# A change to a kernel

A Trainium2 kernel in Tile for eight cores. Each change is traced through the code before it is run; then its result is given, and at the end why.

## The inputs

From the reference program:

~~~python
D_MODEL = 1024
BATCH = 1
SEQ = 2048
DEPTH = 1
D_MIX = D_MODEL
D_SSM = D_MIX // 2
D_ATTN = D_MIX - D_SSM
SSM_P = 16
SSM_G = D_SSM // SSM_P
SSM_N = 64
HEAD_DIM = 64
N_HEADS = D_ATTN // HEAD_DIM
D_IN = D_SSM + 3 * D_ATTN + N_HEADS
D_FF = 4 * D_MODEL
Q_BLOCK = 128
EPS = 1e-6
DT_MIN = 1e-3
DT_MAX = 1e-1
kernel_name = "hybrid_s5_fox_parallel_heads"
_drawn_inputs = setup_float32
def setup_float32(seed: int = 0) -> dict:
    key = jax.random.key(0)
    ks = jax.random.split(key, 22)
    f32 = jnp.float32
    nrm = lambda k, s: jax.random.normal(k, s, f32)
    x = nrm(ks[0], (BATCH, SEQ, D_MODEL))
    ln1_g = 1.0 + 0.02 * nrm(ks[1], (DEPTH, D_MODEL))
    w_in = nrm(ks[2], (DEPTH, D_MODEL, D_IN)) * D_MODEL ** -0.5
    gate_scale = jnp.concatenate([jnp.ones((D_IN - N_HEADS,), f32), jnp.full((N_HEADS,), 0.1, f32)])
    w_in = w_in * gate_scale
    ssm_log_dt = jax.random.uniform(ks[3], (DEPTH, SSM_G), f32, math.log(DT_MIN), math.log(DT_MAX))
    ssm_lambda_re = -0.5 + 0.01 * nrm(ks[4], (DEPTH, SSM_G, SSM_N))
    ssm_lambda_im = jnp.broadcast_to(jnp.pi * jnp.arange(SSM_N, dtype=f32), (DEPTH, SSM_G, SSM_N))
    b_scale = (2.0 * SSM_P) ** -0.5
    ssm_b_re = nrm(ks[5], (DEPTH, SSM_G, SSM_N, SSM_P)) * b_scale
    ssm_b_im = nrm(ks[6], (DEPTH, SSM_G, SSM_N, SSM_P)) * b_scale
    c_scale = (2.0 * SSM_N) ** -0.5
    ssm_c_re = nrm(ks[7], (DEPTH, SSM_G, SSM_P, SSM_N)) * c_scale
    ssm_c_im = nrm(ks[8], (DEPTH, SSM_G, SSM_P, SSM_N)) * c_scale
    ssm_d = nrm(ks[9], (DEPTH, D_SSM))
    glu_w = nrm(ks[10], (DEPTH, D_SSM, D_SSM)) * D_SSM ** -0.5
    glu_b = 0.01 * nrm(ks[11], (DEPTH, D_SSM))
    fgate_b = 4.0 + 0.5 * nrm(ks[12], (DEPTH, N_HEADS))
    gn_ssm_g = 1.0 + 0.02 * nrm(ks[13], (DEPTH, D_SSM))
    gn_attn_g = 1.0 + 0.02 * nrm(ks[14], (DEPTH, D_ATTN))
    w_out = nrm(ks[15], (DEPTH, D_MIX, D_MODEL)) * D_MIX ** -0.5
    ln2_g = 1.0 + 0.02 * nrm(ks[16], (DEPTH, D_MODEL))
    w_up = nrm(ks[17], (DEPTH, D_MODEL, D_FF)) * D_MODEL ** -0.5
    w_down = nrm(ks[18], (DEPTH, D_FF, D_MODEL)) * D_FF ** -0.5
    final_g = 1.0 + 0.02 * nrm(ks[19], (D_MODEL,))
    return {"x": x, "ln1_g": ln1_g, "w_in": w_in, "ssm_log_dt": ssm_log_dt,
            "ssm_lambda_re": ssm_lambda_re, "ssm_lambda_im": ssm_lambda_im,
            "ssm_b_re": ssm_b_re, "ssm_b_im": ssm_b_im, "ssm_c_re": ssm_c_re, "ssm_c_im": ssm_c_im,
            "ssm_d": ssm_d, "glu_w": glu_w, "glu_b": glu_b, "fgate_b": fgate_b,
            "gn_ssm_g": gn_ssm_g, "gn_attn_g": gn_attn_g, "w_out": w_out, "ln2_g": ln2_g,
            "w_up": w_up, "w_down": w_down, "final_g": final_g}
def setup_float32(seed=0):
    import zlib
    import numpy as np
    out = dict(_drawn_inputs(seed))
    spreads = {}
    factors = {'ssm_lambda_re': 200.0,
     'glu_b': 8.0,
     'gn_ssm_g': 68.468,
     'gn_attn_g': 75.968,
     'ln2_g': 13.915,
     'final_g': 23.619,
     'ssm_log_dt': 31.192,
     'ssm_lambda_im': 27.64,
     'ssm_b_re': 38.056,
     'ssm_b_im': 38.016,
     'ssm_c_re': 38.048,
     'ssm_c_im': 37.976}
    for name, (base, spread) in spreads.items():
        noise = np.random.default_rng([zlib.crc32(name.encode()), seed]).standard_normal(out[name].shape)
        drawn = base * np.exp(spread * noise) if base else spread * noise
        out[name] = __import__('jax').numpy.asarray(drawn.astype(out[name].dtype))
    for name, factor in factors.items():
        out[name] = (out[name] * factor).astype(out[name].dtype)
    return out
def setup_inputs():
    return {k: jnp.asarray(v).astype(jnp.bfloat16) for k, v in setup_float32(0).items()}
~~~

## The kernel

This version passes the check below.

~~~python
import math
import struct
import concourse.bass as bass
import concourse.tile as tile
from concourse import mybir
dt = mybir.dt
BF = dt.bfloat16
F32 = dt.float32
AF = mybir.ActivationFunctionType
OP = mybir.AluOpType
AX = mybir.AxisListType
G8 = [list(range(8))]
EPS = 1e-6
MAGIC = 12582912.0
NEG = -1e30
def input_shard_spec():
    ax = ("core_a", "core_b", "hbm")
    return {
        "ssm_log_dt": (None, ax),
        "ssm_lambda_re": (None, ax, None),
        "ssm_lambda_im": (None, ax, None),
        "ssm_b_re": (None, ax, None, None),
        "ssm_b_im": (None, ax, None, None),
        "ssm_c_re": (None, ax, None, None),
        "ssm_c_im": (None, ax, None, None),
        "ssm_d": (None, ax),
    }
def kernel(tc, ins, outs):
    nc = tc.nc
    out = outs[0]
    V, S, P, T = nc.vector, nc.scalar, nc.gpsimd, nc.tensor
    pid = nc.sync.partition_id()
    import contextlib
    with contextlib.ExitStack() as es:
        cst = es.enter_context(tc.sbuf_pool(name="cst", bufs=1))
        wk = es.enter_context(tc.sbuf_pool(name="wk", bufs=2))
        psA = es.enter_context(tc.psum_pool(name="psA", bufs=4))
        psB = es.enter_context(tc.psum_pool(name="psB", bufs=2))
        psC = es.enter_context(tc.psum_pool(name="psC", bufs=2))
        r1 = es.enter_context(tc.sbuf_pool(name="r1", bufs=1))
        r2 = es.enter_context(tc.sbuf_pool(name="r2", bufs=1))
        r3 = es.enter_context(tc.sbuf_pool(name="r3", bufs=1))
        r4 = es.enter_context(tc.sbuf_pool(name="r4", bufs=1))
        r5 = es.enter_context(tc.sbuf_pool(name="r5", bufs=1))
        r6 = es.enter_context(tc.sbuf_pool(name="r6", bufs=1))
        r7 = es.enter_context(tc.sbuf_pool(name="r7", bufs=1))
        dr = es.enter_context(tc.tile_pool(name="dr", bufs=1, space=bass.MemoryType.DRAM))
        place = {}
        for pool, names in ((r1, [("win", 32896)]),
                            (r2, [("qks", 4096), ("qkr", 4096), ("vs", 4096), ("vv", 4096)]),
                            (r3, [("tph", 4096), ("rnc", 4096), ("uv1", 2048), ("uv2", 2048), ("uo1", 2304), ("uo2", 2304)]),
                            (r4, [("COS", 2048), ("SIN", 2048), ("U", 2048), ("t3", 2080), ("t4", 2080), ("VT0", 1024),
                                  ("VT1", 1024), ("Tt", 1024), ("Oa0", 1152), ("Oa1", 1152)]),
                            (r5, [("us", 2048), ("ur", 2048), ("ug", 2048), ("Vt0", 1024), ("Vt1", 1024), ("Zp", 1920), ("cin", 384),
                                  ("xT", 4096), ("lf", 64)]),
                            (r6, [("wout", 16384)]),
                            (r7, [("QT", 4096), ("KT", 4096), ("Va", 2080), ("glu", 4096), ("gnb", 2048)])):
            off = 0
            for n, b in names:
                place[n] = (pool, off)
                off += b
        def C(name, shape, d=F32):
            if name in place:
                pool, off = place[name]
                return pool.tile(shape, d, name=name, offset=off)
            return cst.tile(shape, d, name=name)
        tags = {"junk": ("row", 3), "xn": ("row", 3), "x2": ("row", 3), "yo": ("row", 3),
                "z1": ("f512", 2), "tpr": ("f512", 2), "sst": ("f512", 2), "z2": ("f512", 2), "y2": ("f512", 2), "th": ("f512", 2), "ys": ("f512", 2),
                 "at": ("at", 1), "gT": ("ge", 1), "yn": ("yn", 2), "ge": ("ge", 1)}
        def W(name, shape, d=F32, bufs=None):
            if name in tags:
                tg, nb = tags[name]
                return wk.tile(shape, d, name=name, tag=tg, bufs=nb)
            kw = {} if bufs is None else {"bufs": bufs}
            return wk.tile(shape, d, name=name, **kw)
        xo = C("xo", [128, 2, 1024], BF)
        xsrc = ins["x"][0].rearrange("(h c r) d -> c h r d", h=2, r=8)
        for h in range(2):
            nc.sync.dma_start(out=xo[:, h, :], in_=xsrc[:, h, bass.ds(pid, 1), :])
        pv8 = C("pv8", [16, 2, 64], BF)
        S.dma_start(out=pv8[0:8].rearrange("k j n -> k (j n)"), in_=ins["ln1_g"][0].rearrange("(k p) -> k p", p=128))
        lamin = C("lamin", [8, 2, 64], BF)
        S.dma_start(out=lamin[0:4], in_=ins["ssm_lambda_re"][0].unsqueeze(1).to_broadcast([4, 2, 64]))
        S.dma_start(out=lamin[4:8], in_=ins["ssm_lambda_im"][0].unsqueeze(1).to_broadcast([4, 2, 64]))
        dtb = C("dtb", [128, 4], BF)
        S.dma_start(out=dtb[:], in_=ins["ssm_log_dt"][0].partition_broadcast(128))
        fb = C("fb", [128, 8], BF)
        P.dma_start(out=fb[:], in_=ins["fgate_b"][0].partition_broadcast(128))
        drow = C("drow", [4, 8, 16], BF)
        P.dma_start(out=drow[:], in_=ins["ssm_d"][0].rearrange("(g p) -> g p", p=16).unsqueeze(1).to_broadcast([4, 8, 16]))
        win = C("win", [128, 8, 2056], BF)
        wsrc = ins["w_in"][0].rearrange("(k p) c -> p k c", p=128)
        bP = C("bP", [128, 4, 16], BF)
        bQ = C("bQ", [128, 4, 16], BF)
        cin = C("cin", [64, 3, 64], BF)
        bre = ins["ssm_b_re"][0].rearrange("g n p -> n g p")
        bim = ins["ssm_b_im"][0].rearrange("g n p -> n g p")
        cre = ins["ssm_c_re"][0].rearrange("g p n -> (g p) n")
        cim = ins["ssm_c_im"][0].rearrange("g p n -> (g p) n")
        nc.sync.dma_start(out=win[:, :, 2048:2056], in_=wsrc[:, :, 2048:2056])
        nc.sync.dma_start(out=win[:, :, 1024:1536], in_=wsrc[:, :, 1024:1536])
        nc.sync.dma_start(out=bP[0:64], in_=bre)
        nc.sync.dma_start(out=bP[64:128], in_=bim)
        nc.sync.dma_start(out=bQ[0:64], in_=bim)
        nc.sync.dma_start(out=bQ[64:128], in_=bre)
        P.dma_start(out=cin[:, 0, :], in_=cre)
        P.dma_start(out=cin[:, 2, :], in_=cre)
        P.dma_start(out=cin[:, 1, :], in_=cim)
        for c0 in (512, 0, 1536):
            nc.sync.dma_start(out=win[:, :, c0:c0 + 512], in_=wsrc[:, :, c0:c0 + 512])
        ident = C("ident", [128, 128], BF)
        V.memset(ident[:], 0.0)
        P.affine_select(out=ident[:], in_=ident[:], compare_op=OP.not_equal, fill=1.0, base=0,
                        pattern=[[-1, 128]], channel_multiplier=1)
        mhalf = C("mhalf", [128, 1])
        V.memset(mhalf[:], -0.5)
        tq = C("tq", [128, 8, 16])
        P.iota(tq[:], pattern=[[1, 8], [8, 16]], base=0, channel_multiplier=0, allow_small_or_imprecise_dtypes=True)
        jio = C("jio", [128, 17])
        P.iota(jio[:, 0:9], pattern=[[1, 9]], base=0, channel_multiplier=0, allow_small_or_imprecise_dtypes=True)
        P.iota(jio[:, 9:17], pattern=[[-1, 8]], base=7, channel_multiplier=0, allow_small_or_imprecise_dtypes=True)
        cio = C("cio", [128, 256])
        P.iota(cio[:], pattern=[[1, 256]], base=0, channel_multiplier=0, allow_small_or_imprecise_dtypes=True)
        ustr = C("ustr", [128, 128])
        V.memset(ustr[:], 1.0)
        P.affine_select(out=ustr[:], in_=ustr[:], compare_op=OP.is_gt, fill=0.0, base=0,
                        pattern=[[1, 128]], channel_multiplier=-1)
        ones32 = C("ones32", [128, 128])
        V.memset(ones32[:], 1.0)
        two = C("two", [1, 128], BF)
        V.memset(two[:], 2.0)
        sgn = C("sgn", [128, 1])
        V.memset(sgn[0:64], -1.0)
        V.memset(sgn[64:128], 1.0)
        nsgn = C("nsgn", [128, 1])
        V.memset(nsgn[0:64], 1.0)
        V.memset(nsgn[64:128], -1.0)
        tpr = W("tpr", [128, 128])
        V.tensor_tensor(tpr[:], tq[:].rearrange("p r c -> p (r c)"), ident[:], op=OP.mult)
        tp1 = C("tp1", [128, 1])
        V.reduce_sum(tp1[:], tpr[:], axis=AX.X)
        cmS = C("cmS", [128, 8, 16], BF)
        V.tensor_scalar(cmS[:], tq[:], tp1[:], NEG, op0=OP.is_gt, op1=OP.mult)
        cmT = C("cmT", [128, 8, 16], BF)
        V.tensor_scalar(cmT[:], tq[:], tp1[:], NEG, op0=OP.is_lt, op1=OP.mult)
        QT = C("QT", [128, 2, 8, 8, 16], BF)
        KT = C("KT", [128, 2, 8, 8, 16], BF)
        Va = C("Va", [128, 16, 65], BF)
        V.memset(Va[:, :, 64:65], 1.0)
        Zp = C("Zp", [128, 4, 240], BF)
        V.memset(Zp[:], 0.0)
        qkr = C("qkr", [128, 8, 2, 128], BF)
        vv = C("vv", [128, 2048], BF)
        vTr = vv[0:64].rearrange("p (r h c) -> p r h c", r=8, h=2)
        vTb = vv[64:128].rearrange("p (h n r c) -> p h n r c", h=2, n=8, r=8)
        ur = C("ur", [128, 8, 2, 64], BF)
        lfa = C("lfa", [128, 8, 2])
        gs = [C("gs%d" % h, [128, 8, 64], BF) for h in range(2)]
        ay = [C("ay%d" % h, [128, 8, 64], BF) for h in range(2)]
        def flat(t):
            return t.rearrange("p r h c -> p r (h c)")
        ccm = es.enter_context(contextlib.ExitStack())
        cc = ccm.enter_context(tc.collective(
            replica_groups=G8, sems=9,
            shared_outs=[qkr[0:64], qkr[64:128], vTr, ur[:], lfa[:], gs[0][:], gs[1][:], ay[0][:], ay[1][:]]))
        sems = list(cc.sems)
        def rstd_of(ss, n, eps, tag):
            r = W("rs" + tag, [128, 1])
            P.tensor_scalar(r[:], ss[:], 1.0 / n, eps, op0=OP.mult, op1=OP.add)
            P.tensor_tensor(r[:], r[:], mhalf[:], op=OP.pow)
            return r
        ENG = mybir.EngineType
        man = tc.manual_schedule(engines={ENG.PE, ENG.Activation, ENG.Pool})
        man.__enter__()
        man2 = tc.manual_schedule(engines={ENG.DVE})
        man2.__enter__()
        ones2 = struct.unpack("<f", b"\x80\x3f\x80\x3f")[0]
        def fill(t, v):
            P.memset(t.rearrange("p h n r c -> p (h n r c)").bitcast(F32), v)
        sss = []
        for h in range(2):
            junk = W("junk", [128, 1024], BF)
            ss = W("ss", [128, 1])
            S.activation(junk[:], xo[:, h, :], AF.Square, accum_out=ss[:])
            sss.append(ss)
        warm = psC.tile([128, 512], F32, name="warm", tag="c")
        zf = Zp[:].rearrange("p g c -> p (g c)")
        def warmup(n):
            for _ in range(n):
                T.matmul(warm[:], zf[:, 0:128], zf[:, 0:512], start=True, stop=True, skip_group_check=True)
        warmup(7)
        g1p = psB.tile([128, 8], BF, name="g1p", tag="b")
        T.transpose(g1p[:], pv8[0:8].rearrange("k j n -> k (j n)"), ident[0:8, 0:8])
        lamp = psB.tile([128, 8], BF, name="lamp", tag="b")
        T.transpose(lamp[:], lamin[:].rearrange("g j n -> g (j n)"), ident[0:8, 0:8])
        g1c = C("g1c", [128, 8])
        V.tensor_copy(g1c[:], g1p[:])
        lam = C("lam", [128, 8])
        V.tensor_copy(lam[:], lamp[:])
        lre, lim = lam[:, 0:4], lam[:, 4:8]
        dtt = C("dtt", [128, 4])
        S.activation(dtt[:], dtb[:], AF.Exp)
        alp = C("alp", [128, 4])
        V.tensor_tensor(alp[:], lre, dtt[:], op=OP.mult)
        trn = C("trn", [128, 4])
        V.tensor_tensor(trn[:], lim, dtt[:], op=OP.mult)
        V.tensor_scalar(trn[:], trn[:], 1.0 / (2.0 * math.pi), None, op0=OP.mult)
        def bj(a, n):
            return a.unsqueeze(2).to_broadcast([128, 4, n])
        def jb(a, n):
            return a.unsqueeze(1).to_broadcast([128, 4, n])
        f8 = C("f8", [128, 4])
        V.tensor_scalar(f8[:], trn[:], 8.0, None, op0=OP.mult)
        f8r = C("f8r", [128, 4])
        V.tensor_scalar(f8r[:], f8[:], MAGIC, MAGIC, op0=OP.add, op1=OP.subtract)
        V.tensor_tensor(f8[:], f8[:], f8r[:], op=OP.subtract)
        mag = C("mag", [128, 4, 17])
        V.tensor_tensor(mag[:], bj(alp[:], 17), jb(jio[:], 17), op=OP.mult)
        S.activation(mag[:], mag[:], AF.Exp)
        xT = C("xT", [128, 8, 2, 128], BF)
        xns = []
        for h in range(2):
            r = rstd_of(sss[h], 1024.0, EPS, "x")
            xn = W("xn", [128, 1024], BF)
            V.tensor_scalar(xn[:], xo[:, h, :], r[:], None, op0=OP.mult)
            xns.append(xn)
        tph = C("tph", [128, 4, 256])
        P.tensor_tensor(tph[:], bj(f8[:], 256), jb(cio[:], 256), op=OP.mult)
        ph = C("ph", [128, 4, 17])
        V.tensor_tensor(ph[:], bj(trn[:], 17), jb(jio[:], 17), op=OP.mult)
        warmup(6)
        for h in range(2):
            pt = psB.tile([128, 8, 128], BF, name="ptx", tag="b")
            for k in range(8):
                T.transpose(pt[:, k, :], xns[h][:, 128 * k:128 * k + 128], ident[:])
            V.tensor_tensor(xT[:, :, h, :], pt[:], g1c[:].unsqueeze(2).to_broadcast([128, 8, 128]), op=OP.mult)
        dps = psB.tile([128, 4], BF, name="dps", tag="b")
        T.transpose(dps[:], drow[:].rearrange("g j p -> g (j p)"), ident[0:4, 0:4])
        dcf = C("dcf", [128, 4])
        V.tensor_copy(dcf[:], dps[:])
        cps = psB.tile([128, 2, 64], BF, name="cps", tag="b")
        for j in range(2):
            T.transpose(cps[:, j, :], cin[:, j:j + 2, :].rearrange("q a n -> q (a n)"), ident[0:64, 0:64])
        cPQ = C("cPQ", [128, 2, 4, 16])
        V.tensor_copy(cPQ[:].rearrange("q j g p -> q j (g p)"), cps[:])
        lf = C("lf", [128, 8, 2])
        fp = psB.tile([128, 2, 8], F32, name="fp", tag="b")
        for h in range(2):
            for k in range(8):
                T.matmul(fp[:, h, :], xT[:, k, h, :], win[:, k, 2048:2056], start=(k == 0), stop=(k == 7))
        warmup(3)
        SC = 6.2831850
        def angles(E, x, n, tag):
            rn = C("rn" + tag, [128, 4, n])
            return rn, [lambda: E.tensor_scalar(rn[:], x, MAGIC, MAGIC, op0=OP.add, op1=OP.subtract),
                        lambda: E.tensor_tensor(x, x, rn[:], op=OP.subtract),
                        lambda: E.tensor_scalar(rn[:], x, 0.25, 0.25, op0=OP.is_gt, op1=OP.subtract),
                        lambda: E.tensor_tensor(rn[:], x, rn[:], op=OP.subtract)]
        aim = C("aim", [128, 4, 17])
        are = C("are", [128, 4, 17])
        rnj, steps = angles(V, ph[:], 17, "j")
        for f in steps:
            f()
        S.activation(aim[:], ph[:], AF.Sin, scale=SC)
        S.activation(are[:], rnj[:], AF.Sin, scale=SC)
        fl = W("fl", [128, 2, 8])
        V.tensor_tensor(fl[:], fp[:], fb[:].unsqueeze(1).to_broadcast([128, 2, 8]), op=OP.add)
        nf = W("nf", [128, 2, 8])
        V.tensor_scalar(nf[:], fl[:], -1.0, None, op0=OP.mult)
        V.tensor_tensor(nf[:], nf[:], fl[:], op=OP.min)
        V.tensor_scalar(fl[:], fl[:], 0.0, None, op0=OP.min)
        SIN = C("SIN", [128, 4, 256], BF)
        COS = C("COS", [128, 4, 256], BF)
        fill(KT[64:96], 0.0)
        fill(QT[64:96], ones2)
        fill(KT[96:98], ones2)
        S.activation(nf[:], nf[:], AF.Exp)
        den = C("den", [128, 4])
        t1 = C("t1", [128, 4])
        V.tensor_tensor(den[:], lre, lre, op=OP.mult)
        V.tensor_tensor(t1[:], lim, lim, op=OP.mult)
        V.tensor_tensor(den[:], den[:], t1[:], op=OP.add)
        V.reciprocal(den[:], den[:])
        V.tensor_tensor(aim[:], aim[:], mag[:], op=OP.mult)
        V.tensor_tensor(are[:], are[:], mag[:], op=OP.mult)
        rho = C("rho", [128, 4])
        V.tensor_copy(rho[:], mag[:, :, 8])
        V.tensor_scalar(nf[:], nf[:], 1.0, None, op0=OP.add)
        S.activation(nf[:], nf[:], AF.Ln)
        nr = C("nr", [128, 4])
        V.tensor_scalar(nr[:], are[:, :, 1], 1.0, None, op0=OP.subtract)
        sre = C("sre", [128, 4])
        sim = C("sim", [128, 4])
        V.tensor_tensor(sre[:], nr[:], lre, op=OP.mult)
        V.tensor_tensor(t1[:], aim[:, :, 1], lim, op=OP.mult)
        V.tensor_tensor(sre[:], sre[:], t1[:], op=OP.add)
        V.tensor_tensor(sre[:], sre[:], den[:], op=OP.mult)
        t2 = C("t2", [128, 4])
        V.tensor_tensor(sim[:], aim[:, :, 1], lre, op=OP.mult)
        V.tensor_tensor(t2[:], nr[:], lim, op=OP.mult)
        V.tensor_tensor(sim[:], sim[:], t2[:], op=OP.subtract)
        V.tensor_tensor(sim[:], sim[:], den[:], op=OP.mult)
        Bb = C("Bb", [128, 4, 16])
        Bs = C("Bs", [128, 4, 16])
        tb = C("tb", [128, 4, 16])
        V.tensor_scalar(t1[:], sim[:], sgn[:], None, op0=OP.mult)
        V.tensor_tensor(Bb[:], bP[:], bj(sre[:], 16), op=OP.mult)
        V.tensor_tensor(tb[:], bQ[:], bj(t1[:], 16), op=OP.mult)
        V.tensor_tensor(Bb[:], Bb[:], tb[:], op=OP.add)
        V.tensor_tensor(Bs[:], bQ[:], bj(sre[:], 16), op=OP.mult)
        V.tensor_tensor(tb[:], bP[:], bj(t1[:], 16), op=OP.mult)
        V.tensor_tensor(Bs[:], Bs[:], tb[:], op=OP.subtract)
        V.tensor_tensor(lf[:].rearrange("p s h -> p h s"), fl[:], nf[:], op=OP.subtract)
        cc.remote_dma_broadcast_einops(lfa[:], lf[:], remote_sem=sems[0], rearrange="R p S h -> S p R h")
        cc.wait_inc(sems[0], 16, acquire=[lfa[:]])
        aims = C("aims", [128, 4, 17])
        arens = C("arens", [128, 4, 17])
        V.tensor_scalar(aims[:], aim[:], sgn[:], None, op0=OP.mult)
        V.tensor_scalar(arens[:], are[:], nsgn[:], None, op0=OP.mult)
        Vt = [C("Vt0", [128, 4, 8, 16], BF), C("Vt1", [128, 4, 8, 16], BF)]
        Oa = [C("Oa0", [128, 4, 9, 16], BF), C("Oa1", [128, 4, 9, 16], BF)]
        VT = [C("VT0", [128, 4, 128], BF), C("VT1", [128, 4, 128], BF)]
        Tt = C("Tt", [128, 4, 128], BF)
        U = C("U", [128, 4, 2, 128], BF)
        ug = C("ug", [128, 2, 4, 8, 16], BF)
        qks = C("qks", [128, 8, 2, 128], BF)
        vs = C("vs", [64, 8, 2, 128], BF)
        us = C("us", [128, 8, 2, 64], BF)
        Lt = C("Lt", [128, 16, 3], BF)
        def pw(a, n0, n1):
            return a[:, :, n0:n1].unsqueeze(3).to_broadcast([128, 4, n1 - n0, 16])
        def mid(a, n):
            return a.unsqueeze(2).to_broadcast([128, 4, n, 16])
        uv1, uv2 = C("uv1", [128, 4, 8, 16]), C("uv2", [128, 4, 8, 16])
        uo1, uo2 = C("uo1", [128, 4, 9, 16]), C("uo2", [128, 4, 9, 16])
        def vmat(i):
            ca, xa, cb, xb, o2 = ((are, Bb, aims, Bs, OP.add), (arens, Bs, aim, Bb, OP.add))[i]
            return [lambda: V.tensor_tensor(uv1[:], pw(ca, 9, 17), mid(xa[:], 8), op=OP.mult),
                    lambda: V.tensor_tensor(uv2[:], pw(cb, 9, 17), mid(xb[:], 8), op=OP.mult),
                    lambda: V.tensor_tensor(Vt[i][:], uv1[:], uv2[:], op=o2)]
        def omat(i):
            ca, jx, cb, jy = ((arens, 0, aim, 1), (aims, 0, are, 1))[i]
            P.tensor_tensor(uo1[:], pw(ca, 0, 9), mid(cPQ[:, jx], 9), op=OP.mult)
            P.tensor_tensor(uo2[:], pw(cb, 0, 9), mid(cPQ[:, jy], 9), op=OP.mult)
            P.tensor_tensor(Oa[i][:], uo1[:], uo2[:], op=OP.subtract)
        def vtrans(i):
            vps = psB.tile([128, 4, 128], BF, name="vps", tag="b")
            for g in range(4):
                T.transpose(vps[:, g, :], Vt[i][:, g].rearrange("q j p -> q (j p)"), ident[:])
            V.tensor_copy(VT[i][:], vps[:])
        def tmat():
            tps = psB.tile([128, 4, 128], F32, name="tps", tag="b")
            for g in range(4):
                for i in range(8):
                    T.matmul(tps[:, g, 16 * i:128], Zp[:, g, 112 - 16 * i:240 - 16 * i],
                             Oa[0][:, g, 0:8 - i, :].rearrange("q j p -> q (j p)"),
                             start=(i == 0), stop=(i == 7), skip_group_check=True)
            for g in range(4):
                V.scalar_tensor_tensor(Tt[:, g, :], ident[:], dcf[:, g:g + 1], tps[:, g, :], op0=OP.mult, op1=OP.add)
        vlast = [None]
        def run(gen):
            for _ in gen:
                pass
        def mix(gens, todo, units):
            u = 0
            for g in gens:
                for w in g:
                    u += w
                    if u >= units and todo:
                        u -= units
                        todo.pop(0)()
            for f in todo:
                f()
        def proj_pair_g(c0, dst, scale, m0):
            dv = dst.rearrange("p (m e) h c -> p e m h c", e=2)
            pp = psA.tile([128, 2, 2, 128], F32, name="pp", tag="a")
            for m in range(2):
                cc0 = c0 + 128 * (m0 + m)
                for k in range(8):
                    T.matmul(pp[:, m], win[:, k, cc0:cc0 + 128], xT[:, k], start=(k == 0), stop=(k == 7))
                    if (m, k) != (1, 7):
                        yield 1
            for e in range(2):
                vlast[0] = S.activation(dv[:, e, m0:m0 + 2], pp[64 * e:64 * e + 64], AF.Copy, scale=scale)
            yield 1
        def proj_pair(*a):
            run(proj_pair_g(*a))
        def swap(shared, dst, sem):
            cc.remote_dma_broadcast_einops(shared, dst, remote_sem=sem, rearrange="R p S f -> S p R f")
            cc.wait_inc(sem, 16, acquire=[shared])
        def proj_u_g(h):
            pu = psA.tile([128, 512], F32, name="pu", tag="a")
            for k in range(8):
                T.matmul(pu[:], xT[:, k, h, :], win[:, k, 0:512], start=(k == 0), stop=(k == 7))
                if k < 7:
                    yield 2
            V.tensor_copy(us[:, :, h, :], pu[:].rearrange("p (s e) -> p s e", e=64))
            if h == 1:
                swap(flat(ur[:]), flat(us[:]), sems[3])
            yield 2
        def blocked(t, h):
            return t[:, :, h, :].rearrange("p r (n c) -> p n r c", c=16)
        def kload(h):
            for n in (0, 4):
                V.tensor_copy(KT[0:64, h, n:n + 4], blocked(qkr[64:128], h)[:, n:n + 4])
        def qload(h):
            for n in (0, 4):
                S.activation(QT[0:64, h, n:n + 4], blocked(qkr[0:64], h)[:, n:n + 4], AF.Copy)
        def krows(h):
            lp = psB.tile([3, 8, 128], BF, name="lp", tag="b")
            for r in range(8):
                T.transpose(lp[:, r, :], Lt[:, 8 * h + r, :], ident[:])
            V.tensor_copy(KT[64:67, h].rearrange("p n r c -> p r n c"), lp[:].rearrange("p r (n c) -> p r n c", c=16))
        def vload(h):
            vp = psB.tile([128, 8, 64], BF, name="vp", tag="b")
            for n in range(8):
                T.transpose(vp[:, n, :], vTb[:, h, n].rearrange("p r c -> p (r c)"), ident[64:128, 64:128])
            V.tensor_copy(Va[:, 8 * h:8 * h + 8, 0:64], vp[:])
        def uload(h):
            up = psB.tile([128, 4, 128], BF, name="upp", tag="b")
            for g in range(4):
                T.transpose(up[:, g, :], ug[:, h, g].rearrange("c j p -> c (j p)"), ident[:])
            V.tensor_copy(U[:, :, h, :], up[:])
        def cumsum(fill1):
            pre = C("pre", [128, 2, 8])
            for h in range(2):
                V.tensor_tensor_scan(pre[:, h, :], ones32[:, 0:8], lfa[:, :, h], 0.0, OP.mult, OP.add)
            rsum = C("rsum", [128, 2])
            V.tensor_copy(rsum[:], pre[:, :, 7])
            ofp = psB.tile([128, 2], F32, name="ofp", tag="b")
            T.matmul(ofp[:], ustr[:], rsum[:], start=True, stop=False, skip_group_check=True)
            T.matmul(ofp[:, 1:2], ones32[:], rsum[:, 0:1], start=False, stop=True, skip_group_check=True)
            fill1()
            cs = C("cs", [128, 2, 8])
            V.tensor_tensor(cs[:], pre[:], ofp[:].unsqueeze(2).to_broadcast([128, 2, 8]), op=OP.add)
            csf = cs[:].rearrange("p h r -> p (h r)")
            V.tensor_scalar(csf, csf, -1.0, None, op0=OP.mult)
            for s in range(3):
                V.tensor_copy(Lt[:, :, s], csf)
                if s < 2:
                    V.tensor_tensor(csf, csf, Lt[:, :, s], op=OP.subtract)
        wout = C("wout", [128, 8, 1024], BF)
        glu = C("glu", [128, 4, 512], BF)
        wupA = C("wupA", [128, 8, 1024], BF)
        lz = {}
        def wup(k0, k1, c0, c1):
            if c0 < 1024:
                return wupA[:, k0:k1, c0:c1]
            if c0 < 3072:
                return lz["wupB"][:, k0:k1, c0 - 1024:c1 - 1024]
            return lz["wupC"][:, k0:k1, c0 - 3072:c1 - 3072]
        def wdn(k0, k1, c0, c1):
            b = k0 // 8
            return lz["wdn%d" % b][:, k0 - 8 * b:k1 - 8 * b, c0:c1]
        gnb = C("gnb", [128, 2, 512], BF)
        glub = C("glub", [1, 512], BF)
        l2b = C("l2b", [128, 1024], BF)
        dmas = []
        def wload(o, i):
            d = nc.sync.dma_start(out=o, in_=i)
            tc.add_manual_dep(d.ins, dmas[-2 if len(dmas) > 1 else -1].ins.name,
                              mybir.DependencyInfo(mybir.DependencyClass.Sync, mybir.DependencyReason.DATA),
                              reason="pace")
            dmas.append(d)
        usr = ins["w_up"][0].rearrange("(k p) f -> p k f", p=128)
        dsr = ins["w_down"][0].rearrange("(k p) f -> p k f", p=128)
        def load_up(q0, q1):
            for q in range(q0, q1):
                for k in range(0, 8, 4):
                    wload(wup(k, k + 4, 512 * q, 512 * q + 512), usr[:, k:k + 4, 512 * q:512 * q + 512])
        def load_dn(k0, k1):
            for k in range(k0, k1, 2):
                wload(wdn(k, k + 2, 0, 1024), dsr[:, k:k + 2, :])
        car = C("car", [128, 4])
        t3 = C("t3", [128, 4, 257], BF)
        t4 = C("t4", [128, 4, 257], BF)
        V.memset(t3[:, :, 0:1], 0.0)
        V.memset(t4[:, :, 0:1], 0.0)
        def ssm_a(h):
            c0 = 128 * h
            va = [psA.tile([128, 4, 128], F32, name="va%d" % i, tag="a") for i in range(2)]
            for i in range(2):
                for g in range(4):
                    T.matmul(va[i][:, g, :], VT[i][:, g, :], U[:, g, h, :], start=True, stop=True)
            z1 = W("z1", [128, 4, 128])
            z2 = W("z2", [128, 4, 128])
            V.tensor_tensor(z1[:], va[0][:], COS[:, :, c0:c0 + 128], op=OP.mult)
            V.tensor_tensor(z2[:], va[1][:], SIN[:, :, c0:c0 + 128], op=OP.mult)
            P.tensor_tensor(z1[:], z1[:], z2[:], op=OP.add)
            zs[h] = z1
        zs = {}
        def ssm_a2(h):
            c0 = 128 * h
            z1 = sst = zs[h]
            for g in range(4):
                V.tensor_tensor_scan(sst[:, g, :], rho[:, g:g + 1].to_broadcast([128, 128]), z1[:, g, :],
                                     0.0 if h == 0 else car[:, g:g + 1], OP.mult, OP.add)
            if h == 0:
                V.tensor_copy(car[:], sst[:, :, 127])
            P.tensor_tensor(t3[:, :, 1 + c0:129 + c0], sst[:], COS[:, :, c0:c0 + 128], op=OP.mult)
            P.tensor_tensor(t4[:, :, 1 + c0:129 + c0], sst[:], SIN[:, :, c0:c0 + 128], op=OP.mult)
        def ssm_b(h):
            c0 = 128 * h
            yp = psB.tile([128, 4, 8, 16], F32, name="yp", tag="b")
            for g in range(4):
                o = yp[:, g].rearrange("c j p -> c (j p)")
                T.matmul(o, U[:, g, h, :], Tt[:, g, :], start=True, stop=False)
                T.matmul(o, t3[:, g, c0:c0 + 128], Oa[0][:, g, 1:9].rearrange("q j p -> q (j p)"), start=False, stop=False)
                T.matmul(o, t4[:, g, c0:c0 + 128], Oa[1][:, g, 1:9].rearrange("q j p -> q (j p)"), start=False, stop=True)
            y2 = W("y2", [128, 4, 8, 16])
            S.activation(y2[:], yp[:], AF.Square)
            yps[h], y2s[h] = yp, y2
            P.tensor_scalar(y2[:], y2[:], 0.044715, 1.0, op0=OP.mult, op1=OP.add)
        yps, y2s = {}, {}
        def ssm_c(h):
            yp, y2 = yps[h], y2s[h]
            V.tensor_tensor(y2[:], y2[:], yp[:], op=OP.mult)
            S.activation(y2[:], y2[:], AF.Tanh, scale=math.sqrt(2.0 / math.pi))
        def ssm_d(h):
            yp, y2 = yps[h], y2s[h]
            ge = W("ge", [128, 8, 4, 16], BF)
            for g in range(4):
                V.scalar_tensor_tensor(ge[:, :, g, :], y2[:, g], 1.0, yp[:, g], op0=OP.add, op1=OP.mult)
            cc.remote_dma_broadcast_einops(gs[h][:], ge[:].rearrange("c j g p -> c j (g p)"), remote_sem=sems[5 + h],
                                           rearrange="R p S f -> S p R f")
            cc.wait_inc(sems[5 + h], 16, acquire=[gs[h][:]])
        MX = C("MX", [128, 16, 4])
        P.memset(MX[:], -3.0e38)
        Mt = C("Mt", [128, 16, 2], BF)
        def piece(h, n, b, hk, na, nb, diag):
            lq = QT[0:67, h, n].rearrange("p r c -> p (r c)")
            w = 128 * (nb - na)
            sp = psA.tile([128, 512], F32, name="sp", tag="a")
            T.matmul(sp[:, 0:w], lq, KT[0:67, hk, na:nb].rearrange("p n r c -> p (n r c)"), start=True, stop=not diag,
                     skip_group_check=True)
            if diag:
                T.matmul(sp[:, w - 128:w], ident[:], cmS[:].rearrange("p r c -> p (r c)"), start=False, stop=True,
                         skip_group_check=True)
            V.reduce_max(MX[:, 8 * h + n, b:b + 1], sp[:, 0:w], axis=AX.X)
        def pieces(h, n0, n1):
            todo = []
            for n in range(n0, n1):
                ps = [(0, b, b + 4) for b in (0, 4)] if h else []
                ps += [(h, b, min(b + 4, n + 1)) for b in range(0, n + 1, 4)]
                todo += [(h, n, b) + q + (b == len(ps) - 1,) for b, q in enumerate(ps)]
            return todo
        def maxes(h, n):
            for q in pieces(h, n, n + 1):
                piece(*q)
        def mrows(h, n0, n1):
            mx = W("mx", [128, 8])
            o = 8 * h
            V.reduce_max(mx[:, n0:n1], MX[:, o + n0:o + n1, :], axis=AX.X)
            V.tensor_scalar(Mt[:, o + n0:o + n1, 0], mx[:, n0:n1], -1.0, None, op0=OP.mult)
            V.scalar_tensor_tensor(Mt[:, o + n0:o + n1, 1], mx[:, n0:n1], -1.0, Mt[:, o + n0:o + n1, 0], op0=OP.mult,
                                   op1=OP.subtract)
            mp = psB.tile([2, n1 - n0, 8, 16], BF, name="mp", tag="b")
            for n in range(n0, n1):
                T.transpose(mp[:, n - n0], Mt[:, o + n, :], ident[:])
            S.activation(QT[96:98, h, n0:n1], mp[:], AF.Copy)
        pvs, pts = {}, {}
        def scores(h, k):
            hk, n = k // 8, k % 8
            c0 = 16 * n if hk == h else 0
            lk = KT[0:98, hk, n].rearrange("p r c -> p (r c)")
            pt = W("pt", [128, 8, 128], BF, bufs=3)
            if c0:
                P.memset(pt[:, :, 0:c0], 0.0)
            for b in range(2):
                st = psA.tile([128, 4, 128], F32, name="st", tag="a")
                T.matmul(st[:, :, c0:128].rearrange("p r (n c) -> p r n c", c=16), lk,
                         QT[0:98, h, c0 // 16:8, 4 * b:4 * b + 4, :].rearrange("p n r c -> p r n c"),
                         start=True, stop=hk != h, skip_group_check=True)
                if hk == h:
                    T.matmul(st[:, :, c0:c0 + 16], ident[:], cmT[:, 4 * b:4 * b + 4, :], start=False,
                             stop=True, skip_group_check=True)
                S.activation(pt[:, 4 * b:4 * b + 4, c0:128], st[:, :, c0:128], AF.Exp)
            pts[k] = pt
        def weigh(h, k):
            if k == 0:
                pvs[h] = [psC.tile([128, 4, 65], F32, name="pv%d" % b, tag="c") for b in range(2)]
            nk = 8 * (h + 1)
            for j in range(8):
                T.matmul(pvs[h][j // 4][:, j % 4, :], pts[k][:, j, :], Va[:, k, :],
                         start=(k == 0 and j % 4 == 0), stop=(k == nk - 1), skip_group_check=True)
        def att_send(h):
            at = W("at", [128, 8, 64], BF)
            for b in range(2):
                pb = pvs[h][b]
                rc = W("rc", [128, 4])
                V.reciprocal(rc[:], pb[:, :, 64])
                V.tensor_tensor(at[:, 4 * b:4 * b + 4, :], pb[:, :, 0:64], rc[:].unsqueeze(2).to_broadcast([128, 4, 64]),
                                op=OP.mult)
            cc.remote_dma_broadcast_einops(ay[h][:], at[:], remote_sem=sems[7 + h], rearrange="R p S f -> S p R f")
            cc.wait_inc(sems[7 + h], 16, acquire=[ay[h][:]])
        def tpose(src, n, dst):
            tp = psB.tile([128, n, 128], BF, name="tp", tag="b")
            for k in range(n):
                T.transpose(tp[:, k, :], src[:, 128 * k:128 * k + 128], ident[:])
            V.tensor_copy(dst, tp[:])
        mixT = [C("mixT%d" % h, [128, 8, 128], BF) for h in range(2)]
        zps = {}
        def glu_a(h):
            gT = W("gT", [128, 4, 128], BF)
            gf = gs[h][:].rearrange("p s f -> p (s f)")
            tpose(gf, 4, gT[:])
            zp = psB.tile([128, 512], F32, name="zp", tag="b")
            for k in range(4):
                T.matmul(zp[:], gT[:, k, :], glu[:, k, :], start=(k == 0), stop=False)
            T.matmul(zp[:], two[:], glub[:], start=False, stop=True)
            zps[h] = zp
        def glu_b(h):
            gf = gs[h][:].rearrange("p s f -> p (s f)")
            zp = zps[h]
            th = W("th", [128, 512])
            S.activation(th[:], zp[:], AF.Tanh, scale=0.25)
            ths[h] = th
        ths = {}
        def glu_bb(h):
            gf = gs[h][:].rearrange("p s f -> p (s f)")
            th = ths[h]
            ys = th
            V.scalar_tensor_tensor(ys[:], th[:], 1.0, gf, op0=OP.add, op1=OP.mult)
            junk = W("junk", [128, 1024], BF)
            ss = W("ss", [128, 1])
            S.activation(junk[:, 0:512], ys[:], AF.Square, accum_out=ss[:])
            r = rstd_of(ss, 512.0, 16.0 * EPS, "s")
            glur[h] = (r, ys)
        glur = {}
        def glu_bc(h):
            r, ys = glur[h]
            yn = W("yn", [128, 512], BF)
            V.scalar_tensor_tensor(yn[:], ys[:], r[:], gnb[:, 0, :], op0=OP.mult, op1=OP.mult)
            yns[h, 0] = yn
        def glu_c(h):
            yn = yns[h, 0]
            tpose(yn[:], 4, mixT[h][:, 0:4, :])
        yns = {}
        def att_a(h):
            af = ay[h][:].rearrange("p s f -> p (s f)")
            junk = W("junk", [128, 1024], BF)
            ss = W("ss", [128, 1])
            S.activation(junk[:, 0:512], af, AF.Square, accum_out=ss[:])
            r = rstd_of(ss, 512.0, EPS, "a")
            attr[h] = r
        attr = {}
        def att_ab(h):
            af = ay[h][:].rearrange("p s f -> p (s f)")
            r = attr[h]
            yn = W("yn", [128, 512], BF)
            V.scalar_tensor_tensor(yn[:], af, r[:], gnb[:, 1, :], op0=OP.mult, op1=OP.mult)
            yns[h, 1] = yn
        def att_b(h):
            yn = yns[h, 1]
            tpose(yn[:], 4, mixT[h][:, 4:8, :])
        h1s, hTs = {}, {}
        ops = {}
        def out_mm(h, k0, k1, first, last):
            for b in range(2):
                if first:
                    ops[h, b] = psA.tile([128, 512], F32, name="op", tag="a")
                for k in range(k0, k1):
                    T.matmul(ops[h, b][:], mixT[h][:, k, :], wout[:, k, 512 * b:512 * b + 512],
                             start=first and k == k0, stop=last and k == k1 - 1)
        def out_fin(h):
            h1 = W("h1", [128, 1024])
            h1s[h] = h1
            for b in range(2):
                V.tensor_tensor(h1[:, 512 * b:512 * b + 512], ops[h, b][:], xo[:, h, 512 * b:512 * b + 512], op=OP.add)
        def norm2_a(h):
            h1 = h1s[h]
            junk = W("junk", [128, 1024], BF)
            ss = W("ss", [128, 1])
            S.activation(junk[:], h1[:], AF.Square, accum_out=ss[:])
            r = rstd_of(ss, 1024.0, EPS, "m")
            n2r[h] = r
        n2r = {}
        def norm2_ab(h):
            h1, r = h1s[h], n2r[h]
            x2 = W("x2", [128, 1024], BF)
            V.scalar_tensor_tensor(x2[:], h1[:], r[:], l2b[:], op0=OP.mult, op1=OP.mult)
            x2s[h] = x2
        x2s = {}
        def norm2_b(h):
            x2 = x2s[h]
            x2T = mixT[h]
            tpose(x2[:], 8, x2T[:])
            hT = C("hT0", [128, 32, 128], BF) if h == 0 else r6.tile([128, 32, 128], BF, name="hT1", offset=0)
            hTs[h] = (x2T, hT)
        def up_chunk(h, q):
            x2T, hT = hTs[h]
            up = psB.tile([128, 4, 128], F32, name="up", tag="b")
            for f in range(4):
                for k in range(8):
                    T.matmul(up[:, f, :], wup(k, k + 1, 512 * q + 128 * f, 512 * q + 128 * f + 128)[:, 0, :], x2T[:, k, :],
                             start=(k == 0), stop=(k == 7))
            rl = W("rl", [128, 4, 128], BF)
            S.activation(rl[:], up[:], AF.Relu)
            V.tensor_tensor(hT[:, 4 * q:4 * q + 4, :], rl[:], rl[:], op=OP.mult)
        dns = {}
        def down_mm(h, b, k0, k1):
            hT = hTs[h][1]
            if k0 == 0:
                dns[h, b] = psC.tile([128, 512], F32, name="dn", tag="c")
            for k in range(k0, k1):
                T.matmul(dns[h, b][:], hT[:, k, :], wdn(k, k + 1, 512 * b, 512 * b + 512)[:, 0, :], start=(k == 0), stop=(k == 31))
        def down_half(h, b):
            h1 = h1s[h]
            if b == 0:
                dns[h] = (W("junk", [128, 1024], BF), W("ss2", [128, 2]))
            junk, ss2 = dns[h]
            hb = h1[:, 512 * b:512 * b + 512]
            V.tensor_tensor(hb, dns[h, b][:], hb, op=OP.add)
            S.activation(junk[:, 512 * b:512 * b + 512], hb, AF.Square, accum_out=ss2[:, b:b + 1])
        def down_fin(h):
            h1, ss2 = h1s[h], dns[h][1]
            ss = W("ss", [128, 1])
            P.tensor_tensor(ss[:], ss2[:, 0:1], ss2[:, 1:2], op=OP.add)
            r = rstd_of(ss, 1024.0, EPS, "f")
            yo = W("yo", [128, 1024], BF)
            V.scalar_tensor_tensor(yo[:], h1[:], r[:], fgb[:], op0=OP.mult, op1=OP.mult)
            return yo
        def gather(h, yo):
            cf.remote_dma_broadcast_einops(og[h][:], yo[:], remote_sem=fsem[h], repeat="R p f -> S p R f")
            cf.wait_inc(fsem[h], 16, acquire=[og[h][:]])
            osrc = out[0].rearrange("(h c r) d -> h c r d", h=2, r=8)
            for c in range(2):
                (nc.sync, nc.scalar)[c].dma_start(out=osrc[h][64 * c:64 * c + 64], in_=og[h][64 * c:64 * c + 64])
        def seg(name, pool, shape):
            lz[name] = pool.tile(shape, BF, name=name, offset=0)
        proj_pair(1024, qks[64:128], 1.0, 0)
        proj_pair(1024, qks[64:128], 1.0, 2)
        swap(flat(qkr[64:128]), flat(qks[64:128]), sems[1])
        omat(0)
        proj_pair(512, qks[0:64], 0.125, 0)
        for f in vmat(0):
            f()
        V.tensor_copy(Zp[:, :, 112:128], Bb[:])
        rnc, steps = angles(V, tph[:], 256, "c")
        steps[0]()
        steps[1]()
        proj_pair(512, qks[0:64], 0.125, 2)
        swap(flat(qkr[0:64]), flat(qks[0:64]), sems[2])
        omat(1)
        kload(0)
        cumsum(steps[2])
        steps[3]()
        krows(0)
        qload(0)
        S.activation(SIN[:], tph[:], AF.Sin, scale=SC)
        S.activation(COS[:], rnc[:], AF.Sin, scale=SC)
        qload(1)
        vtrans(0)
        work = [lambda q=q: piece(*q) for q in pieces(0, 0, 8)]
        v1 = vmat(1)
        work.insert(4, v1[0])
        work.insert(6, v1[1])
        work.insert(8, v1[2])
        mix([proj_u_g(0), proj_u_g(1), proj_pair_g(1536, vs[:], 1.0, 0), proj_pair_g(1536, vs[:], 1.0, 2)],
            work, 5)
        P.tensor_copy(ug[:, 0], ur[:, :, 0, :].rearrange("c j (g p) -> c g j p", p=16))
        swap(flat(vTr), flat(vs[:]), sems[4])
        vtrans(1)
        mrows(0, 0, 8)
        kload(1)
        P.tensor_copy(vTb[:, 0], blocked(vTr, 0))
        uload(0)
        krows(1)
        ssm_a(0)
        man2.__exit__(None, None, None)
        dmas.append(vlast[0])
        wload(glu[:], ins["glu_w"][0].rearrange("(k p) f -> p k f", p=128))
        wload(glub[:], ins["glu_b"][0:1, :])
        wload(gnb[:, 0, :], ins["gn_ssm_g"][0].partition_broadcast(128))
        wload(gnb[:, 1, :], ins["gn_attn_g"][0].partition_broadcast(128))
        wload(l2b[:], ins["ln2_g"][0].partition_broadcast(128))
        wsr = ins["w_out"][0].rearrange("(k p) f -> p k f", p=128)
        for k in range(0, 8, 2):
            wload(wout[:, k:k + 2, :], wsr[:, k:k + 2, :])
        load_up(0, 2)
        seg("wupB", r1, [128, 8, 2048])
        load_up(2, 6)
        todo = pieces(1, 0, 8)
        def mxs(n):
            for _ in range(n):
                if todo:
                    piece(*todo.pop(0))
        scores(0, 0)
        vload(0)
        mxs(1)
        scores(0, 1)
        weigh(0, 0)
        ssm_a2(0)
        mxs(1)
        scores(0, 2)
        weigh(0, 1)
        mxs(1)
        tmat()
        mxs(1)
        scores(0, 3)
        weigh(0, 2)
        mxs(2)
        scores(0, 4)
        weigh(0, 3)
        mxs(2)
        scores(0, 5)
        ssm_b(0)
        weigh(0, 4)
        mxs(2)
        scores(0, 6)
        weigh(0, 5)
        mxs(2)
        scores(0, 7)
        weigh(0, 6)
        ssm_c(0)
        mxs(1)
        weigh(0, 7)
        ssm_d(0)
        att_send(0)
        P.tensor_copy(ug[:, 1], ur[:, :, 1, :].rearrange("c j (g p) -> c g j p", p=16))
        P.tensor_copy(vTb[:, 1], blocked(vTr, 1))
        for i, pool in ((0, r3), (2, r5)):
            seg("wdn%d" % i, pool, [128, 8, 1024])
            load_dn(8 * i, 8 * i + 8)
        mxs(3)
        vload(1)
        seg("wupC", r2, [128, 8, 1024])
        load_up(6, 8)
        mxs(3)
        uload(1)
        ssm_a(1)
        mxs(4)
        ssm_a2(1)
        mxs(len(todo))
        glu_a(0)
        glu_b(0)
        mrows(1, 0, 8)
        att_a(0)
        glu_bb(0)
        def act1(k):
            if k == 1:
                att_ab(0)
                att_b(0)
            if k == 2:
                glu_bc(0)
                glu_c(0)
            if k == 3:
                ssm_b(1)
                seg("wdn1", r4, [128, 8, 1024])
                load_dn(8, 16)
            if k == 4:
                out_mm(0, 0, 8, True, True)
                out_fin(0)
            if k == 5:
                ssm_c(1)
                norm2_a(0)
            if k == 6:
                ssm_d(1)
                norm2_ab(0)
            if k == 8:
                norm2_b(0)
            if k in (9, 11, 13):
                up_chunk(0, (k - 9) // 2)
            if k == 14:
                glu_a(1)
            if k == 15:
                glu_b(1)
        scores(1, 0)
        for k in range(1, 16):
            scores(1, k)
            weigh(1, k - 1)
            act1(k)
        weigh(1, 15)
        att_send(1)
        glu_bb(1)
        up_chunk(0, 3)
        glu_bc(1)
        up_chunk(0, 4)
        glu_c(1)
        up_chunk(0, 5)
        up_chunk(0, 6)
        up_chunk(0, 7)
        att_a(1)
        att_ab(1)
        att_b(1)
        out_mm(1, 0, 8, True, True)
        out_fin(1)
        fgb = r6.tile([128, 1024], BF, name="fgb", offset=8192)
        seg("wdn3", r7, [128, 8, 1024])
        load_dn(24, 32)
        wload(fgb[:], ins["final_g"][:].partition_broadcast(128))
        norm2_a(1)
        norm2_ab(1)
        down_mm(0, 0, 0, 32)
        down_half(0, 0)
        down_mm(0, 1, 0, 16)
        norm2_b(1)
        down_mm(0, 1, 16, 32)
        down_half(0, 1)
        up_chunk(1, 0)
        yo0 = down_fin(0)
        for q in range(1, 8):
            up_chunk(1, q)
        ccm.close()
        og = [r1.tile([128, 8, 1024], BF, name="og%d" % h, offset=16384 * h) for h in range(2)]
        cf = es.enter_context(tc.collective(replica_groups=G8, sems=2, shared_outs=[og[0][:], og[1][:]]))
        fsem = list(cf.sems)
        gather(0, yo0)
        for b in range(2):
            down_mm(1, b, 0, 32)
            down_half(1, b)
        gather(1, down_fin(1))
        man.__exit__(None, None, None)
~~~

## The check

Each version is built for the chip and then run in the instruction-level simulator with its race detector on. The run must end, and the outputs must be finite and agree with the reference within bounds. A version can fail by a data race, a semaphore race, a deadlock, NaN or inf, wrong values, a read of memory that it has not written, or a refusal by the build. The simulator fills memory that was never written with NaN and refuses most reads of bytes that still belong to an earlier tile. Tile gives a tile its slot at its first write; tiles of one tag take their slots in the order in which the code first writes them, while other ready work may be reordered; a deadlock over slots is found when the kernel is built.

## Change 1, to the kernel above

~~~diff
--- before.py
+++ after.py
@@ -128,6 +128,7 @@
         ones32 = C("ones32", [128, 128])
         V.memset(ones32[:], 1.0)
         two = C("two", [1, 128], BF)
+        tiny = C("tiny", [1, 1])
         V.memset(two[:], 2.0)
         sgn = C("sgn", [128, 1])
         V.memset(sgn[0:64], -1.0)
@@ -761,12 +762,16 @@
         P.tensor_copy(ug[:, 0], ur[:, :, 0, :].rearrange("c j (g p) -> c g j p", p=16))
         swap(flat(vTr), flat(vs[:]), sems[4])
         vtrans(1)
+        S.activation(tiny[:], two[0:1, 0:1], AF.Exp)
         mrows(0, 0, 8)
         kload(1)
         P.tensor_copy(vTb[:, 0], blocked(vTr, 0))
         uload(0)
         krows(1)
+        tmat()
         ssm_a(0)
+        P.tensor_copy(ug[:, 1], ur[:, :, 1, :].rearrange("c j (g p) -> c g j p", p=16))
+        P.tensor_copy(vTb[:, 1], blocked(vTr, 1))
         man2.__exit__(None, None, None)
         dmas.append(vlast[0])
         wload(glu[:], ins["glu_w"][0].rearrange("(k p) f -> p k f", p=128))
@@ -794,9 +799,7 @@
         mxs(1)
         scores(0, 2)
         weigh(0, 1)
-        mxs(1)
-        tmat()
-        mxs(1)
+        mxs(2)
         scores(0, 3)
         weigh(0, 2)
         mxs(2)
@@ -817,50 +820,48 @@
         weigh(0, 7)
         ssm_d(0)
         att_send(0)
-        P.tensor_copy(ug[:, 1], ur[:, :, 1, :].rearrange("c j (g p) -> c g j p", p=16))
-        P.tensor_copy(vTb[:, 1], blocked(vTr, 1))
         for i, pool in ((0, r3), (2, r5)):
             seg("wdn%d" % i, pool, [128, 8, 1024])
             load_dn(8 * i, 8 * i + 8)
-        mxs(3)
+        mxs(2)
         vload(1)
         seg("wupC", r2, [128, 8, 1024])
         load_up(6, 8)
-        mxs(3)
         uload(1)
-        ssm_a(1)
-        mxs(4)
-        ssm_a2(1)
         mxs(len(todo))
-        glu_a(0)
-        glu_b(0)
         mrows(1, 0, 8)
         att_a(0)
-        glu_bb(0)
         def act1(k):
             if k == 1:
+                glu_a(0)
+                glu_b(0)
+                ssm_a(1)
+            if k == 2:
                 att_ab(0)
                 att_b(0)
-            if k == 2:
+            if k == 3:
+                glu_bb(0)
+                ssm_a2(1)
+            if k == 4:
                 glu_bc(0)
                 glu_c(0)
-            if k == 3:
+            if k == 5:
                 ssm_b(1)
                 seg("wdn1", r4, [128, 8, 1024])
                 load_dn(8, 16)
-            if k == 4:
+            if k == 6:
                 out_mm(0, 0, 8, True, True)
                 out_fin(0)
-            if k == 5:
+            if k == 7:
                 ssm_c(1)
                 norm2_a(0)
-            if k == 6:
+            if k == 8:
                 ssm_d(1)
                 norm2_ab(0)
-            if k == 8:
+            if k == 10:
                 norm2_b(0)
-            if k in (9, 11, 13):
-                up_chunk(0, (k - 9) // 2)
+            if k in (11, 12, 13):
+                up_chunk(0, k - 11)
             if k == 14:
                 glu_a(1)
             if k == 15:
~~~

### Trace

1. The diff, hunk by hunk.
   - `tiny = C("tiny", [1, 1])`: one new F32 tile in `cst`, 4 bytes per partition before padding.
   - After `vtrans(1)`: `S.activation(tiny[:], two[0:1, 0:1], AF.Exp)`. `tmat()` moves in front of `ssm_a(0)` (psB tag `b`, `Zp`, `Oa[0]`, `dcf`, `Tt`). The Pool copies into `ug[:, 1]` and `vTb[:, 1]` move up behind `ssm_a(0)`.
   - In pass 0: the `tmat()` call goes and `mxs(1)` twice becomes `mxs(2)`.
   - After `att_send(0)`: the two Pool copies go; the `mxs` counts change; `ssm_a(1)`, `ssm_a2(1)`, `glu_a(0)`, `glu_b(0)` and `glu_bb(0)` leave this place.
   - In `act1`: k=1 runs `glu_a(0)`, `glu_b(0)`, `ssm_a(1)`; k=2 `att_ab`, `att_b`; k=3 `glu_bb(0)`, `ssm_a2(1)`; k=4 `glu_bc`, `glu_c`; k=5 `ssm_b(1)` and `wdn1`; k=6, 7, 8 and 10 the later stages; `up_chunk` at 11, 12, 13. Tags touched include `f512`, `a`, `b`, `row`, `yn`, `ge`.

2. `tiny`. Is its source written, and is the operand legal? `V.memset(two[:], 2.0)` fills all 128 bf16 elements of the one partition long before, and ScalarE may write SBUF in F32. Nothing reads `tiny`. The growth is one small tile. This place closes.

3. `tmat()` moved up. Its matmuls read `Zp` and `Oa[0]`. `Zp` is zeroed at the start and gets `V.tensor_copy(Zp[:, :, 112:128], Bb[:])` before the mix; `omat(0)` writes `Oa[0]` on Pool before that. `dcf` is copied from `dps` early. So every byte has a writer earlier in the code under the same name. `Tt` lives at its own offset in r4, and its reader `ssm_b(0)` stays later. In psB, `krows(1)` takes a slot whose copy precedes the `tps` reads on the DVE list; `tps` needs one slot and frees it after four `scalar_tensor_tensor`. No circular need appears there.

4. The Pool copies moved up. Does `ug[:, 1]` have its source? `swap(flat(ur[:]), ...)` runs in `proj_u_g` at h == 1 with `cc.wait_inc(sems[3], 16, acquire=[shared])`, and `vTr` is acquired by the `sems[4]` wait of the `swap` in front of `vtrans(1)`. Both come before the copies. The destinations are the h=1 halves, which no h=0 reader (`uload(0)`, `vload(0)`) names. The Pool is one of the engines of `man`, so the copies now stand in front of the pass 0 Pool work; they need only arrived data. This closes.

5. The tag `f512`. The table gives `"z1": ("f512", 2)`, with `z2`, `y2`, `th`, `tpr`, `sst` and `ys` on the same tag: two slots for all. Only real `W` calls count: `sst = zs[h]` and `ys = th` are aliases. Each tile is 512 F32 elements, 2048 bytes, apart from `tpr`, which is smaller.
   First writes before the change: `tpr`, z1(0), z2(0), y2(0), z1(1), z2(1), th(0), y2(1), th(1).
   After the change `glu_b(0)` stands before `ssm_a(1)`, both at k=1: `tpr`, z1(0), z2(0), y2(0), th(0), z1(1), z2(1), y2(1), th(1).

6. How long does th(0) live? `glu_b`: `S.activation(th[:], zp[:], AF.Tanh, scale=0.25)` is its first write. `glu_bb` sets `ys = th`, rewrites it in place and squares it. `glu_bc` reads `ys[:]` in `V.scalar_tensor_tensor(yn[:], ys[:], r[:], gnb[:, 0, :], ...)`. So th(0) holds its slot until `glu_bc(0)`, which is now at k=4.

7. How many slots does `ssm_a(1)` need at once? `V.tensor_tensor(z1[:], ...)` writes one, `V.tensor_tensor(z2[:], ...)` a second, and `P.tensor_tensor(z1[:], z1[:], z2[:], op=OP.add)` reads both. z1(1) lives on to the t3 and t4 products of `ssm_a2(1)`.
   Slot trip by hand: y2(0) frees at `ssm_d(0)`, z1(0) at the end of `ssm_a2(0)`, z2(0) at the first Pool add. When k=1 begins, both slots are or become free. th(0) takes one and z1(1) takes the other. z2(1) then needs either th(0) or z1(1) to end.

8. Can z1(1) end first? Its last readers follow the Pool add, and the add needs z2(1). No.
   Can th(0) end first? `glu_bc(0)` needs `r` from `glu_bb(0)`, which comes from `rstd_of(ss, 512.0, 16.0 * EPS, "s")`. That function is two Pool instructions: `P.tensor_scalar(r[:], ...)` and `P.tensor_tensor(r[:], r[:], mhalf[:], op=OP.pow)`.

9. Could the Pool run those two before the add of `ssm_a(1)`? `man = tc.manual_schedule(engines={ENG.PE, ENG.Activation, ENG.Pool})` is open until the last line, so the Pool keeps the code order. In that order the add is issued at k=1 and the `rstd_of` pair at k=3. The Trainium skill says the GpSimd queue is strict FIFO, so an instruction held at the head keeps back the ones behind it.
   Could the DVE's freedom help? `man2` covers the DVE only until `man2.__exit__`, so by k=1 DVE work may be reordered. The DVE can run the in-place `ys` update early, but it cannot make `r`. Neither can ACT, whose Square only supplies `ss`.

10. The cycle closed: z2(1)'s first write needs th(0)'s slot; th(0)'s release needs `glu_bc(0)`; `glu_bc(0)` needs `r`; `r` needs the Pool past its add; the add needs z2(1). Could z2(1) be first written before th(0)? Tiles of one tag are first written in code order, and th(0) precedes both. Even with z1(1) and z2(1) in other slots there are only two, and three tiles must be live together.
    The old order had no such need: `ssm_a(1)` and `ssm_a2(1)` stood in front of `glu_b(0)`, so z2(1) was freed by its add, whose Pool place came before any `rstd_of` of `glu_bb(0)`.

11. The rest, briefly. `ssm_b(1)` at k=5 comes after `ssm_a2(1)` at k=3 in code, and `wdn1` on r4 follows `ssm_b(1)`, so those tiles still end before the load. yp(1) holds a psB slot from k=5 to k=8, and `norm2_b(0)` with its transpose is at k=10, so psB `b` is not the tighter place. In psA the unread `va[1]` of `ssm_a(1)` would hold one of four slots while z2(1) waits; that only adds to the stall.

12. Weighing. The moves in steps 2 to 4 have earlier writers and waits. The reorder of `glu_b(0)` against `ssm_a(1)` puts three live tiles on a two-slot tag, with the only release behind the blocked Pool add. It holds on every schedule that keeps the Pool's code order, and such a slot cycle is found while the kernel is built, before any value or access is checked. The forecast is a deadlock.

Verdict before the run: it deadlocks (chance of passing: 4 in 100).

### Result

The version deadlocked.

~~~text
concourse.bass_interp.DeadlockException: Deadlock detected!
Tile wdn1_1285 (needed by I-1286, InstDMACopy from kernel.py::461) is waiting for a slot of tag 'offset=0 bytes=16384 bufs=1 align_bytes=32' of pool 'r4' (bufs=1); live tiles on the bytes of that tag's free slots: COS_345, Oa0_394, Oa1_395, SIN_344, Tt_398, U_399, t3_416, t4_417.
Tile z2_1176 (needed by I-1178, InstTensorTensor from kernel.py::489) is waiting for a slot of tag 'f512' of pool 'wk' (bufs=2); all of that tag's slots are held by th_1163, z1_1175.
If the tiles on a line above must be live at the same time, raise bufs= for their tag or give some of them another tag.
If tiles on the same bytes must be live at the same time, give one of them other bytes, for example with offset= or a larger ring window.
Core 0, ins I-1179, InstTensorTensor from kernel.py::490 deadlocked waiting for instruction I-1178, InstTensorTensor from kernel.py::489 to complete in instruction I-1179
Core 0, ins I-1223, InstTensorScalarPtr from kernel.py::170 deadlocked waiting for instruction I-1179, InstTensorTensor from kernel.py::490 to start in instruction I-1223
Core 0, ins I-1224, InstTensorTensor from kernel.py::171 deadlocked waiting for instruction I-1223, InstTensorScalarPtr from kernel.py::170 to complete in instruction I-1224
Core 0, ins I-1225, InstTensorScalarPtr from kernel.py::497 deadlocked waiting for instruction I-1179, InstTensorTensor from kernel.py::490 to complete in instruction I-1225
Core 0, ins I-1226, InstTensorScalarPtr from kernel.py::497 deadlocked waiting for instruction I-1179, InstTensorTensor from kernel.py::490 to complete in instruction I-1226
Core 0, ins I-1229, InstTensorTensor from kernel.py::501 deadlocked waiting for instruction I-1225, InstTensorScalarPtr from kernel.py::497 to complete in instruction I-1229
Core 0, ins I-1229, InstTensorTensor from kernel.py::501 deadlocked waiting for instruction I-1226, InstTensorScalarPtr from kernel.py::497 to complete in instruction I-1229
[cut]
~~~

## Trying a fix

Steps 7 to 10 found it: z2_1176, needed by I-1178, waits on th_1163 and z1_1175; Pool add I-1179 holds back `rstd_of` at I-1223 and I-1224. The r4 wait of wdn1_1285 follows. z2(1) must be written before th(0); swapping two calls suffices.

~~~diff
--- before.py
+++ after.py
@@ -835,6 +835,6 @@
             if k == 1:
                 glu_a(0)
+                ssm_a(1)
                 glu_b(0)
-                ssm_a(1)
             if k == 2:
                 att_ab(0)
~~~

The order becomes z1(1), z2(1), th(0), y2(1). The first two take the slots of pass 0; the Pool add frees z2(1) for th(0), and the end of z1(1) or th(0) frees one for y2(1). `zp` keeps its psB slot a little longer, but `ssm_a(1)` uses only psA, where exps have freed earlier `st` tiles. No bytes are added. The remaining risk is a fault hidden behind the moved Pool copies or `tmat()`, which looks small. Chance of passing: 88 in 100.

The patched version passed the check.

The run confirms that the swap breaks the slot cycle and that no second fault hid behind it in the check; the patched version was not run on a chip. The patch cures the fault and gives up only the start of th(0)'s Tanh ahead of `ssm_a(1)`. "z2(1) must be written before th(0)" is too strong: a third `f512` slot or a separate tag for `th` also breaks the cycle, though its space was not tested.

## Why change 1 failed

The deciding rule, that tiles of one tag are first written in code order, is stated with the check. The two slots come from the tag table, and `man` keeps the Pool in code order.

On a chip. The build stops while the instructions are being ordered, so no program exists and nothing reaches a chip.

The trace in hindsight. Step 10 decided it, and the message confirms its two holders and the Pool add in front of `rstd_of`. Step 5's list of first writes recounts correctly for both orders, and step 9 rightly ruled out relief from DVE reordering. Step 11 expected the r4 tiles to end before the `wdn1` load; that is right of the code order, and the message lists them live because work that still uses them, such as the `ssm_a2(1)` products, is stuck behind the Pool add. The failing run does not test the moves closed in steps 2 to 4; the patched version leaves them as they were, and it passed the check.

To carry over. When calls are reordered, list the first writes of each shared tag in the new order, and check that every slot's release does not wait, through data or through an engine kept in code order, on an instruction that needs that slot.
